# A change to a kernel

A Trainium2 kernel in Tile. Each change is traced through the code before it is run; then its result is given, and at the end why.

## The inputs

From the reference program:

~~~python
D_MODEL = 1024
BATCH = 1
SEQ = 2048
DEPTH = 1
RMS_EPS = 1e-6
N_BRANCH = 3
S5_WIDTH = D_MODEL // 2
S5_GROUP = 16
S5_GROUPS = S5_WIDTH // S5_GROUP
S5_STATE = 64
S5_STEP_MIN = 1e-3
S5_STEP_MAX = 1e-1
ATT_HEAD_DIM = 64
ATT_PAIRS = ((128, 1), (512, 4), (2048, 16))
ATT_HEADS_PER_GROUP = 4
ATT_HEADS = len(ATT_PAIRS) * ATT_HEADS_PER_GROUP
ATT_WIDTH = ATT_HEADS * ATT_HEAD_DIM
ATT_OUT_WIDTH = ATT_HEADS_PER_GROUP * ATT_HEAD_DIM
ATT_BLOCK = 128
SSD_HEAD_DIM = 64
SSD_WIDTH = 3 * D_MODEL // 4
SSD_HEADS = SSD_WIDTH // SSD_HEAD_DIM
SSD_GROUPS = 2
SSD_STATE = 128
SSD_CONV = 4
SSD_CHUNK = 128
SSD_CONV_DIM = SSD_WIDTH + 2 * SSD_GROUPS * SSD_STATE
SSD_DT_MIN = 1e-3
SSD_DT_MAX = 1e-1
IN_SPLITS = (S5_WIDTH, S5_WIDTH,
             ATT_WIDTH, ATT_WIDTH, ATT_WIDTH, ATT_OUT_WIDTH,
             SSD_CONV_DIM, SSD_HEADS, SSD_WIDTH,
             N_BRANCH * D_MODEL)
IN_WIDTH = sum(IN_SPLITS)
kernel_name = "hybrid_s5_dilated_attn_ssd_gated_merge"
~~~

The reference program's inputs, by name, type and shape:

~~~text
x: float32 [1, 2048, 1024]
norm_w: float32 [1, 1024]
w_in: float32 [1, 1024, 8716]
s5_a_re: float32 [1, 32, 64]
s5_a_im: float32 [1, 32, 64]
s5_log_step: float32 [1, 32]
s5_b_re: float32 [1, 32, 64, 16]
s5_b_im: float32 [1, 32, 64, 16]
s5_c_re: float32 [1, 32, 16, 64]
s5_c_im: float32 [1, 32, 16, 64]
s5_d: float32 [1, 512]
s5_glu_w: float32 [1, 512, 512]
s5_glu_b: float32 [1, 512]
q_norm_w: float32 [1, 64]
k_norm_w: float32 [1, 64]
conv_w: float32 [1, 4, 1280]
conv_b: float32 [1, 1280]
dt_bias: float32 [1, 12]
ssd_a_log: float32 [1, 12]
ssd_d: float32 [1, 12]
ssd_norm_w: float32 [1, 768]
proj_a: float32 [1, 512, 1024]
proj_b: float32 [1, 256, 1024]
proj_c: float32 [1, 768, 1024]
w_out: float32 [1, 1024, 1024]
~~~

## The kernel

This version passes the check below. Parts that the changes do not touch are left out, as marked.

~~~python
import math
from contextlib import ExitStack
import concourse.bass as bass
import concourse.tile as tile
from concourse import bacc as _bacc
from concourse import mybir
from concourse.bass_utils import run_bass_kernel_spmd
from concourse.masks import make_identity
F32 = mybir.dt.float32
F32R = mybir.dt.float32r
BF16 = mybir.dt.bfloat16
I32 = mybir.dt.int32
# ... lines 13 to 16 left out
S = 2048
D = 1024
P = 128
KT = D // P
EPS = 1e-6
C_UA, C_ZA, C_Q, C_K, C_V, C_ZB = 0, 512, 1024, 1792, 2560, 3328
C_XBC, C_DT, C_ZC, C_G = 3584, 4864, 4876, 5644
# ... lines 24 to 30 stand in the diff
        self.nc, self.pool, self.shape, self.bufs, self.n = nc, pool, list(shape), bufs, 0
    def t(self, dt=F32):
        self.n += 1
        return self.pool.tile(self.shape, dt, name=f"sm{self.shape[-1]}_{self.n}", tag=f"sm{self.shape[-1]}", bufs=self.bufs)
    def poly(self, x, cs):
        nc = self.nc
        p = self.t()
        nc.vector.tensor_scalar(p, x, cs[0], cs[1], op0=ALU.mult, op1=ALU.add)
# ... lines 39 to 45 left out
        nc.vector.tensor_scalar(k, x, scale, 12582912.0, op0=ALU.mult, op1=ALU.add)
# ... lines 47 to 132 left out
class Hybrid:
    def __init__(self, tc, A, out):
        self.tc, self.nc, self.A, self.out = tc, tc.nc, A, out
    def setup(self, ctx):
        tc, nc, A = self.tc, self.nc, self.A
        self.cst = ctx.enter_context(tc.tile_pool(name="cst", bufs=1))
        self.ps = ctx.enter_context(tc.tile_pool(name="ps", bufs=1, space=PSUM))
        def dram(name, shape):
            return tc.dram_tile(shape, F32, name=name)
# ... lines 142 to 144 left out
        self.o_d = [dram(f"o_d{g}", [S, 4, 66]) for g in range(3)]
# ... lines 146 to 149 left out
        self.xs_d = dram("xs_d", [S, 768])
        self.bm_d = dram("bm_d", [S, 256])
        self.bmT_d = dram("bmT_d", [256, S])
        self.cmT_d = dram("cmT_d", [256, S])
        self.g_d = dram("g_d", [3 * D, S])
        self.ks_d = dram("ks_d", [16, 32, 240])
        self.y5_d = dram("y5_d", [512, 8, 256])
        self.ya_d = dram("ya_d", [512, 8, 256])
        self.yb_d = dram("yb_d", [256, S])
        self.yc_d = dram("yc_d", [768, S])
        self.hT_d = dram("hT_d", [P, KT, 1024])
        self.nw = self.cst.tile([P, KT], F32, name="nw")
        nc.sync.dma_start(self.nw, A["norm_w"][0].rearrange("(k p) -> p k", p=P))
        self.tab_d = dram("tab_d", [P, 8, 4 * TABW])
        self.rho_d = dram("rho_d", [P, 32])
        self.p1_d = dram("p1_d", [P, 32, P])
        self.o1_d = dram("o1_d", [P, 32, P])
# ... lines 167 to 172 stand in the diff
        self.nhalf = c.tile([P, 16], F32, name="nhalf")
        nc.gpsimd.memset(self.nhalf, -0.5)
        self.dtb = c.tile([P, 16, 12], F32, name="dtb")
    def consts(self):
        nc, A, c = self.nc, self.A, self.cst
# ... lines 178 to 215 left out
        nc.gpsimd.tensor_scalar(out, ss, scale, eps, op0=ALU.mult, op1=ALU.add)
        nc.gpsimd.tensor_tensor(out, out, self.nhalf[:, :n], op=ALU.pow)
    def mmps(self, shape, name):
        return self.ps.tile(shape, F32, name=name, tag="mm", bufs=3)
    def ct(self, name, shape, dt=F32, tag=None, bufs=1):
        return self.jp.tile(list(shape), dt, name=name, tag=tag or name, bufs=bufs)
    def sct(self, name, shape, dt=F32, tag=None, bufs=1):
        return self.sp.tile(list(shape), dt, name=name, tag=tag or name, bufs=bufs)
    def cps(self, shape, name):
        return self.ps.tile(shape, F32, name=name, tag="c", bufs=5)
    def quad(self, name):
        return tuple(self.hp.tile([P, 4, 512], F32R, name=f"{name}_{x}", tag=x, bufs=4) for x in ("hi", "lo"))
    def hT_tiles(self, tb):
        quads = [self.quad(f"hT{tb}_{b}") for b in range(2)]
        self.hT[tb] = [tuple(q[:, k, :] for q in qs) for qs in quads for k in range(4)]
# ... lines 231 to 236 left out
    def norm_tile(self, tt, xh, w=None):
# ... lines 238 to 258 left out
        self.nc.scalar.activation(hi, src, AF.Copy, scale=nw)
        self.nc.vector.scalar_tensor_tensor(lo, src, nw, hi.bitcast(F32), op0=ALU.mult, op1=ALU.subtract)
    def a0(self):
        nc = self.nc
        xs = [self.load_x(tt) for tt in range(2)]
# ... lines 264 to 268 left out
        raw = self.wload("q0_0", [(C_Q, 256)])
        xs += [self.load_x(tt) for tt in range(2, 4)]
        for tt in range(8):
# ... lines 272 to 280 left out
    def a0_early(self):
        nc = self.nc
        for tt in range(8, 16):
            for b, pt in enumerate(self.norm_tile(tt, self.load_x(tt))):
                e = self.ev(f"xe{tt}_{b}", (P, 4, P))
                nc.scalar.copy(e, pt)
                nc.sync.dma_start(self.hT_d[:, b * 4:b * 4 + 4, (tt - 8) * P:(tt - 7) * P], e)
            yield
    def a0_late(self, tb):
        nc = self.nc
        self.hT_tiles(tb)
        for k, (hi, lo) in enumerate(self.hT[tb]):
# ... lines 293 to 298 stand in the diff
        raw = self.wp.tile([P, KT, 268], F32, name=f"wr_{name}", tag="wr", bufs=1)
        w = A["w_in"][0].rearrange("(k p) c -> p k c", p=P)
        o = 0
        for c0, m in specs:
            nc.sync.dma_start(raw[:, :, o:o + m], w[:, :, c0:c0 + m])
            o += m
        return raw, n
    def wtile(self, name, specs):
        return self.wsplit(name, *self.wload(name, specs))
    def wsplit(self, name, raw, n):
# ... lines 309 to 311 left out
            h = self.wp.tile([P, 2, 268], F32R, name=f"wh_{name}_{j}", tag="wh", bufs=6)
            l = self.wp.tile([P, 2, 268], F32R, name=f"wl_{name}_{j}", tag="wl", bufs=6)
# ... lines 314 to 319 left out
    def tok_unit(self, wt, tb, tt, n, ps):
        nc = self.nc
        t = slice(tt * P, (tt + 1) * P)
        for kt in range(KT):
            hi, lo = self.hT[tb][kt]
            wh, wl = wt[0][kt // 2][:, kt % 2, :n], wt[1][kt // 2][:, kt % 2, :n]
# ... lines 326 to 328 left out
    def ch_unit(self, wt, tb, m, ps):
        nc = self.nc
        c = slice(m * P, (m + 1) * P)
        for kt in range(KT):
            hi, lo = self.hT[tb][kt]
            wh, wl = wt[0][kt // 2][:, kt % 2, c], wt[1][kt // 2][:, kt % 2, c]
            nc.tensor.matmul(ps, wh, hi, start=kt == 0, stop=False)
            nc.tensor.matmul(ps, wh, lo, start=False, stop=False)
            nc.tensor.matmul(ps, wl, hi, start=False, stop=kt == KT - 1)
# ... lines 338 to 340 left out
    def ev(self, name, shape=(P, 512)):
        return self.gp.tile(list(shape), F32, name=name, tag="ev", bufs=9)
    def main_qkv(self, half):
# ... lines 344 to 346 left out
        for kind, g in units:
            c0 = {"q": C_Q, "k": C_K, "v": C_V, "z": C_ZB}[kind] + 256 * g
            dst = {"q": self.q_d, "k": self.k_d, "v": self.v_d, "z": [self.zb_d]}[kind][g]
            wt = self.first_w if half == 0 and c0 == C_Q else self.wtile(f"{kind}{g}_{half}", [(c0, 256)])
# ... lines 351 to 365 left out
    def head_norm(self, nm, ps, e):
# ... lines 367 to 369 left out
        nc.scalar.copy(e, ps)
# ... lines 371 to 374 left out
        nc.vector.tensor_mul(e8, e8,
                             ss[:, 1, :].unsqueeze(2).to_broadcast([P, 8, 64]))
    def silu2(self, nm, z, out, zin=None):
        nc = self.nc
        t = self.ev(f"t_{nm}", tuple(z.shape))
        nc.scalar.activation(t, z, AF.Tanh, scale=0.5)
        nc.vector.scalar_tensor_tensor(out, t, 1.0, z if zin is None else zin, op0=ALU.add, op1=ALU.mult)
# ... lines 382 to 387 stand in the diff
                    r0 = (u % 2) * 256 + m * P
                    nm = f"uz{u}_{m}_{tb}"
                    ps = self.mmps([P, 512], f"ps_{nm}")
                    self.ch_unit(wt, tb, m, ps)
                    e = self.ev(f"e_{nm}", (P, 8, 64))
                    ev = e.rearrange("p j c -> p c j")
                    pv = ps.rearrange("p (c j) -> p c j", j=8)
                    if u < 2:
                        nc.scalar.copy(ev, pv)
                        dst = self.ua_d
                    else:
                        t = self.ev(f"t_{nm}")
                        nc.scalar.activation(t, ps, AF.Tanh, scale=0.5)
                        nc.vector.scalar_tensor_tensor(ev, t.rearrange("p (c j) -> p c j", j=8), 1.0, pv,
                                                       op0=ALU.add, op1=ALU.mult)
                        dst = self.za_d
                    nc.sync.dma_start(dst[r0:r0 + P, :, tb * 64:(tb + 1) * 64], e)
                    yield
# ... lines 406 to 411 stand in the diff
                ct = u * 2 + m
                for tb in (2 * half, 2 * half + 1):
                    ps = self.mmps([P, 512], f"ps_xbc{ct}_{tb}")
                    self.ch_unit(wt, tb, m, ps)
                    flow.append(self.conv(ct, tb, ps))
                    for c in reversed(flow):
                        next(c, None)
# ... lines 419 to 421 left out
            for _ in c:
                pass
# ... lines 424 to 430 stand in the diff
            nc.vector.tensor_copy(xb[:, 0:3], self.halo[:, ct, :])
        nc.scalar.copy(xb[:, 3:515], ps)
        nc.gpsimd.tensor_copy(self.halo[:, ct, :], xb[:, 512:515])
        acc = self.ev(f"ac_{nm}")
        cw = self.convw
        nc.scalar.activation(acc, ps, AF.Identity, scale=cw[:, ct, 3:4], bias=cw[:, ct, 4:5])
        for k in range(3):
            nc.vector.scalar_tensor_tensor(acc, xb[:, k:k + 512], cw[:, ct, k:k + 1], acc,
                                           op0=ALU.mult, op1=ALU.add)
        yield
        t = self.ev(f"t_{nm}")
# ... lines 442 to 444 left out
        t0 = tb * 512
# ... lines 446 to 454 left out
        yt = self.ev(f"yt_{nm}", (P, 4, P))
        nc.scalar.copy(yt, pt)
        d, c0 = (self.xs_d, ct * P) if ct < 6 else (self.bm_d, (ct - 6) * P)
        nc.sync.dma_start(d[t0:t0 + 512, c0:c0 + P].rearrange("(i p) c -> p i c", p=P), yt)
    def main_dtz(self, half):
        nc = self.nc
        wt = self.wtile(f"dt_{half}", [(C_DT, 268)])
        for tb in (2 * half, 2 * half + 1):
            for pr in range(2):
# ... lines 464 to 470 left out
                nc.sync.dma_start(self.out_rows(self.zc_d, tb, pr)[:, :, 0:256], e)
                yield
        for u in range(1, 3):
            wt = self.wtile(f"zc{u}_{half}", [(C_ZC + u * 256, 256)])
            for tb in (2 * half, 2 * half + 1):
                for pr in range(2):
                    nm = f"zc{u}_{tb}_{pr}"
                    ps = self.mmps([P, 2, 256], f"ps_{nm}")
                    for a in range(2):
                        self.tok_unit(wt, tb, pr * 2 + a, 256, ps[:, a, :])
                    e = self.ev(f"e_{nm}", (P, 2, 256))
# ... lines 482 to 505 stand in the diff
            order = [(0, n) for n in range(8 * half, 8 * half + 8)]
        elif g == 1:
            order = [(r, n) for r in range(4) for n in (2 * half, 2 * half + 1)]
        else:
            order = [(r, 0) for r in range(16)]
        blocks = [self.AttBlock(self, g, r, n) for r, n in order]
        prev = {}
        nb = len(blocks)
        for k in range(-2, nb):
            if k + 2 < nb:
                blocks[k + 2].load(prev)
            if 0 <= k + 1 < nb:
                blocks[k + 1].heads(prev)
            if k >= 0:
                blocks[k].weights()
            yield
            if 0 <= k + 1 < nb:
                blocks[k + 1].scores()
            if k >= 0:
                blocks[k].values()
            yield
    class AttBlock:
        def __init__(self, par, g, r, n):
            self.h, self.nc, self.g, self.r, self.n = par, par.nc, g, r, n
# ... lines 530 to 536 stand in the diff
            h, n = self.h, self.n
            self.qb, self.kb, self.vb = (self.fetch(w, s, n) for w, s in
                                         (("qb", h.q_d), ("kb", h.k_d), ("vb", h.v_d)))
            self.kp = None
            if n and (self.r, n - 1) not in chain:
                self.kp, self.vp = self.fetch("kp", h.k_d, n - 1), self.fetch("vp", h.v_d, n - 1)
            chain[(self.r, n)] = self
        def flip(self, what, blk, pt, col):
# ... lines 545 to 547 left out
            t = h.ct(f"{what}{self.nm}", [P, 2, P], tag="akT" if col else "aqT", bufs=4 if col else 2)
# ... lines 549 to 553 left out
        def heads(self, chain):
# ... lines 555 to 558 left out
            if self.n:
                if self.kp is None:
                    b = chain[(self.r, self.n - 1)]
                    pv = (b.kT, b.vb)
                else:
                    pv = (self.flip("kpT", self.kp, self.h.cps([P, 2, P], f"akp{self.nm}"), 1), self.vp)
                self.parts.insert(0, (0, *pv))
        def scores(self):
            h_, nc, nm, parts = self.h, self.nc, self.nm, self.parts
# ... lines 568 to 574 stand in the diff
                    for j in range(2):
                        sl = slice(j * 64, j * 64 + 64)
                        nc.tensor.matmul(ss[j][:, hp, w - off, :], self.qT[sl, hp, :], kk[sl, hp, :],
                                         start=True, stop=True)
            for h in range(4):
                nc.vector.tensor_tensor_reduce(out=sm[:, h], in0=ss[h % 2][:, h // 2], in1=h_.amask[:, off:, :],
                                               scale=1.0, scalar=-3.0e38, op0=ALU.add, op1=ALU.max,
                                               accum_out=ob[:, h, 65:66])
            nc.vector.tensor_scalar(ml, ob[:, :, 65], -1.0, None, op0=ALU.mult)
            for h in range(4):
                nc.scalar.activation(sm[:, h], sm[:, h], AF.Exp, bias=ml[:, h:h + 1], accum_out=ob[:, h, 64:65])
        def weights(self):
            h_, nc, nm = self.h, self.nc, self.nm
            self.pT = []
            for i in range(len(self.parts)):
                t = h_.ct(f"pT{nm}_{i}", [P, 4, P], tag="apT", bufs=3)
                pp = h_.cps([P, 4, P], f"ap{nm}_{i}")
                for h in range(4):
                    nc.tensor.transpose(pp[:, h, :], self.sm[:, h, i, :], h_.ident)
                if i:
                    nc.scalar.copy(t, pp)
                else:
                    nc.vector.tensor_copy(t, pp)
                self.pT.append(t)
        def values(self):
            h_, nc, nm = self.h, self.nc, self.nm
            po = h_.cps([P, 4, 64], f"ao{nm}")
            for h in range(4):
                for i, (_, _, vv) in enumerate(self.parts):
                    nc.tensor.matmul(po[:, h, :], self.pT[i][:, h, :], vv[:, h * 64:(h + 1) * 64],
                                     start=i == 0, stop=i == len(self.parts) - 1)
            nc.vector.tensor_copy(self.ob[:, :, 0:64], po)
            nc.sync.dma_start(h_.o_d[self.g].rearrange("(n i r) h c -> n r i h c", i=P, r=DIL[self.g])[self.n, self.r],
                              self.ob)
    def merge(self):
# ... lines 610 to 643 stand in the diff
    def ssd_dt(self, half, pool):
        nc = self.nc
        hp = self.hpar
        sm = Small(nc, pool, [P, 96], 7)
        t8 = slice(half * 8, half * 8 + 8)
        def v(a):
            return a.rearrange("p (t h) -> p t h", h=12)
        if half == 0:
            Small(nc, pool, [P, 12]).exp(hp[:, 1, :], out=hp[:, 3, :])
            yield
        x = sm.t()
        nc.vector.tensor_add(v(x), self.dtb[:, t8, :], hp[:, 0, :].unsqueeze(1).to_broadcast([P, 8, 12]))
        c = self.cst
        self.dt = c.tile([P, 96], F32, name=f"dt{half}", tag="dt", bufs=2)
        adt = c.tile([P, 96], F32, name=f"adt{half}", tag="adt", bufs=1)
        sm.softplus(x, out=self.dt)
        yield
        nc.vector.scalar_tensor_tensor(v(adt), v(self.dt), -1.0,
                                       hp[:, 3, :].unsqueeze(1).to_broadcast([P, 8, 12]),
                                       op0=ALU.mult, op1=ALU.mult)
        self.ahl = c.tile([P, 2, 96], F32, name=f"ahl{half}", tag="ahl", bufs=2)
        hi = c.tile([P, 96], F32R, name=f"ahi{half}", tag="ahi", bufs=1)
        nc.vector.tensor_copy(hi, adt)
        nc.vector.tensor_copy(self.ahl[:, 0, :], hi.bitcast(F32))
        nc.vector.tensor_sub(self.ahl[:, 1, :], adt, hi.bitcast(F32))
        ps = self.cps([P, 3, 96], f"acs{half}")
        for i, m in enumerate((self.tle, self.tgt, self.ones)):
            nc.tensor.matmul(ps[:, i, :], m, adt, start=True, stop=True)
        self.edc = c.tile([P, 3, 96], F32, name=f"edc{half}", tag="edc", bufs=2)
        nc.scalar.activation(self.edc, ps, AF.Exp)
# ... lines 674 to 697 stand in the diff
        nc.gpsimd.tensor_mul(hd(xdt), hd(xs), hb(dt))
        nc.gpsimd.tensor_mul(hd(xs), hd(xs), hb(self.hpar[:, 2, :]))
        xdd = self.sct(f"sxdd{ch}", [P, 768], tag="sxdd", bufs=1)
        nc.gpsimd.tensor_mul(hd(xdd), hd(xdt), hb(edc[:, 1, :]))
        gps = self.cps([P, 2, P], f"sg{ch}")
        for g in range(2):
            nc.tensor.matmul(gps[:, g, :], bT[:, g, :], cT[:, g, :], start=True, stop=True)
        gm = self.sct(f"sgm{ch}", [P, 2, P], tag="sgm", bufs=1)
        nc.vector.tensor_mul(gm, gps, self.tle.unsqueeze(1).to_broadcast([P, 2, P]))
        yield
        y = xs
        for g in range(2):
            gc = slice(g * 384, (g + 1) * 384)
            ms = []
            for s in range(2):
# ... lines 713 to 722 left out
                m = self.sct(f"sm_{ch}_{h0}", [P, 3, P], tag="smm", bufs=3)
                nc.scalar.activation(m, dps, AF.Exp)
                nc.vector.tensor_mul(m, m, gm[:, g, :].unsqueeze(1).to_broadcast([P, 3, P]))
                ms.append(m)
                yield
            yd = self.cps([P, 384], f"syd{ch}_{g}")
            for j in range(6):
                h = g * 6 + j
                nc.tensor.matmul(yd[:, j * 64:j * 64 + 64], ms[j // 3][:, j % 3, :], xdt[:, h * 64:(h + 1) * 64],
                                 start=True, stop=True)
# ... lines 733 to 739 stand in the diff
            nc.vector.tensor_add(y[:, gc], y[:, gc], yd)
            if ch < 15:
                sp = self.cps([P, 384], f"ssp{ch}_{g}")
                nc.tensor.matmul(sp, bm[:, g * P:(g + 1) * P], xdd[:, gc], start=True, stop=True)
                st = self.state[:, gc]
                if ch:
                    nc.gpsimd.tensor_mul(hd(st), hd(st),
                                         edc[:, 2, g * 6:g * 6 + 6].unsqueeze(2).to_broadcast([P, 6, 64]))
                    nc.vector.tensor_add(st, st, sp)
# ... lines 749 to 754 stand in the diff
        self.rsqrt(ss[:, 1:2], ss[:, 0:1], 1, 1.0 / 768, 4.0 * EPS)
        nc.vector.tensor_scalar(y, y, ss[:, 1:2], None, op0=ALU.mult)
        yt = z.rearrange("p (k t) -> p k t", t=P)
        for b in range(2):
            pt = self.cps([P, 3, P], f"spt{ch}_{b}")
            for j in range(3):
                k = b * 3 + j
                nc.tensor.transpose(pt[:, j, :], y[:, k * P:(k + 1) * P], self.ident)
# ... lines 763 to 768 stand in the diff
        prm = self.ct("s5prm", [P, 3, 32])
        ld = self.ct("s5ld", [32, 2, 2, 64])
        for i, w in enumerate(("s5_a_re", "s5_a_im")):
            for j in range(2):
                nc.sync.dma_start(ld[:, i, j, :], A[w][0])
        nc.sync.dma_start(prm[:, 2, :], A["s5_log_step"].partition_broadcast(P))
        pt = self.cps([P, 2, 32], "s5pt")
# ... lines 776 to 779 left out
        def put(off, wd, src):
            nc.sync.dma_start(self.tab_d[:, :, off * 4:(off + wd) * 4], src)
# ... lines 782 to 857 left out
        for i, w in enumerate(("s5_c_re", "s5_c_im")):
            src = A[w][0].rearrange("(b g) i p -> (g i) b p", g=8)
# ... lines 860 to 871 left out
        for lev in range(2):
# ... lines 873 to 876 left out
            pr, pi = cs, sn
# ... lines 878 to 925 left out
        nc, A = self.nc, self.A
        v, gp = nc.vector, nc.gpsimd
# ... lines 928 to 987 left out
    def s5(self):
        nc = self.nc
        v, gp = nc.vector, nc.gpsimd
        rho = self.ct("s5rho", [P, 32])
        nc.sync.dma_start(rho, self.rho_d)
        def load(b):
            gs = slice(b * 4, b * 4 + 4)
            def t4(name, src, shape=(P, 4, P)):
# ... lines 996 to 1004 left out
            wt = t4("w", self.wt_d[:, gs], (P, 4, 2, 256))
            t0 = t4("t0", None)
# ... lines 1007 to 1011 left out
        lo, hi = slice(0, 64), slice(64, 128)
        for b in range(8):
            u, p1, wt, t0, o1 = todo.pop()
            yt = self.ct(f"s5y{b}", [P, 4, 256], tag="s5y", bufs=1)
# ... lines 1016 to 1048 left out
    def s5_glu(self):
        nc, A = self.nc, self.A
        v, gp = nc.vector, nc.gpsimd
# ... lines 1052 to 1060 left out
        for j in range(8):
            def rows(d):
                return d[:, j, :].rearrange("(t p) c -> p t c", p=P)
            def t4(name, dt=F32, bufs=1):
# ... lines 1065 to 1090 left out
            v.scalar_tensor_tensor(q, q, 1.0, za, op0=ALU.add, op1=ALU.mult)
            nc.sync.dma_start(rows(self.ya_d), q)
    def out_weights(self):
        nc, A = self.nc, self.A
        for j in range(20):
            if j < 4:
                src, k, scale = A["proj_a"], j, 0.125
            elif j < 6:
                src, k, scale = A["proj_b"], j - 4, 0.5
            elif j < 12:
# ... lines 1101 to 1119 stand in the diff
        yh, yl = [], []
        for kt in range(12):
            if kt % 4 == 0:
                hq, lq = self.quad(f"fy{tb}_{kt}")
            y = self.ev(f"fy{tb}_{kt}")
            if kt < 4:
                nc.sync.dma_start(y.rearrange("p (j c) -> p j c", j=8),
                                  self.ya_d[kt * P:(kt + 1) * P, :, tb * 64:(tb + 1) * 64])
                src = y.rearrange("p (j c) -> p c j", j=8)
            else:
                d, k = (self.yb_d, kt - 4) if kt < 6 else (self.yc_d, kt - 6)
                nc.sync.dma_start(y, d[k * P:(k + 1) * P, tb * 512:(tb + 1) * 512])
                src = y
            h, l = hq[:, kt % 4, :], lq[:, kt % 4, :]
            hv, lv = h, l
            if kt < 4:
                hv, lv = (a.rearrange("p (c j) -> p c j", j=8) for a in (h, l))
            nc.scalar.copy(hv, src)
            nc.vector.tensor_sub(lv, src, hv.bitcast(F32))
            yh.append(h)
            yl.append(l)
        return yh, yl
# ... lines 1142 to 1146 left out
    def final(self):
        nc, A, ep = self.nc, self.A, self.ep
        for tb in range(4):
# ... lines 1150 to 1152 left out
            for dt in range(8):
# ... lines 1154 to 1156 left out
                for b, (k0, k1) in enumerate(((0, 4), (4, 6), (6, 12))):
                    gt = self.ev(f"fg{nm}_{b}")
# ... lines 1159 to 1172 left out
                    h, l = (ep.tile([P, 512], F32R, name=f"fm{nm}_{x}", tag=f"m{x}", bufs=4) for x in ("hi", "lo"))
# ... lines 1174 to 1178 left out
            for cg in range(4):
                nm = f"{tb}_{cg}"
                W = self.fw(f"fo{nm}", self.wo_d[cg], 8, 256)
                def rows(d, pr):
                    r0 = tb * 512 + pr * 256
                    return d[0, r0:r0 + 256, cg * 256:(cg + 1) * 256].rearrange("(a p) c -> p a c", p=P)
                pss = [self.mmps([P, 2, 256], f"op{nm}_{pr}") for pr in range(2)]
                for a, ks in ([(0, range(7)), (2, range(7)), (0, [7]), (2, [7])] if cg == 0 else
                              [(0, range(8)), (2, range(8))]) + [(1, range(8)), (3, range(8))]:
                    ps = pss[a // 2][:, a % 2, :]
                    t = slice(a * P, (a + 1) * P)
                    for k in ks:
                        nc.tensor.matmul(ps, mh[k][:, t], W[k][0], start=k == 0, stop=False)
# ... lines 1192 to 1198 stand in the diff
                    nc.sync.dma_start(rows(self.out, pr), x)
                yield
    def main(self):
        first = []
        for half, order in enumerate(((self.main_qkv, self.main_dtz, self.main_xbc, self.main_uz, self.main_gates),
                                      (self.main_uz, self.main_qkv, self.main_dtz, self.main_xbc, self.main_gates))):
            for f in order:
                first.append((f, half))
        def early(gen, n):
            for _ in range(n):
                yield next(gen)
        def chain(*gens):
            for g in gens:
                yield from g
# ... lines 1213 to 1225 left out
        def open_pool(name):
            st = ExitStack()
            return st, st.enter_context(self.tc.tile_pool(name=name, bufs=1, side="right"))
        def run(jobs, until):
            nonlocal u
            adv = steps(jobs)
            while u < until:
                if next(units, 0) is None:
                    u += 1
                    adv(u)
                else:
                    break
            adv(10 ** 6)
        def all_units():
            for k, (f, half) in enumerate(first):
# ... lines 1241 to 1243 left out
                elif k == 5:
                    self.a0_late(3)
                yield from f(half)
        u, units = 0, all_units()
        st, self.jp = open_pool("jp0")
        run([(self.s5_setup(), 18, 2, 38)], 40)
# ... lines 1250 to 1278 stand in the diff
        for k, _ in enumerate(self.final()):
            if k % 3 == 0:
                next(merge, None)
            if k < 28:
                for _ in range(2 if k % 2 == 0 else 1):
                    next(ssd, None)
# ... lines 1285 to 1292 stand in the diff
        with ExitStack() as ctx:
# ... lines 1294 to 1301 stand in the diff
_INS = ["x", "norm_w", "w_in", "s5_a_re", "s5_a_im", "s5_log_step", "s5_b_re", "s5_b_im", "s5_c_re", "s5_c_im",
        "s5_d", "s5_glu_w", "s5_glu_b", "q_norm_w", "k_norm_w", "conv_w", "conv_b", "dt_bias", "ssd_a_log",
        "ssd_d", "ssd_norm_w", "proj_a", "proj_b", "proj_c", "w_out"]
# ... lines 1305 to 1317 left out
~~~

## The check

Each version is built for the chip and then run in the instruction-level simulator with its race detector on. The run must end, and the outputs must be finite and agree with the reference within bounds. A version can fail by a data race, a semaphore race, a deadlock, NaN or inf, wrong values, a read of memory that it has not written, or a refusal by the build. The simulator fills memory that was never written with NaN and refuses most reads of bytes that still belong to an earlier tile. Tile gives a tile its slot at its first write; tiles of one tag take their slots in the order in which the code first writes them, while other ready work may be reordered; a deadlock over slots is found when the kernel is built.

## Change 1, to the kernel above

~~~diff
--- before.py
+++ after.py
@@ -24,7 +24,7 @@
 DIL = (1, 4, 16)
 NEG = -1.0e30
 TABW = 162
-ATTEND = 256
+ATTEND = 250
 S5END = 196
 class Small:
     def __init__(self, nc, pool, shape, bufs=12):
@@ -167,6 +167,8 @@
         self.wt_d = dram("wt_d", [P, 32, 2, 256])
         self.pw_d = dram("pw_d", [8, P, 2, 12, P])
         self.wo_d = dram("wo_d", [4, P, 2, 8, 256])
+        self.gw_d = dram("gw_d", [12, 7, P, 2 * 512])
+        self.sum_d = dram("sum_d", [2, 4, P, 512])
         c = self.cst
         self.ident = c.tile([P, P], F32, name="ident")
         make_identity(nc, self.ident)
@@ -293,6 +295,16 @@
             e = self.ev(f"xl{tb}_{k}")
             nc.sync.dma_start(e, self.hT_d[:, k, (tb - 2) * 512:(tb - 1) * 512])
             self.put_hT(k, e, hi, lo)
+    def left_pool(self, name):
+        st = ExitStack()
+        self.left.append(st)
+        return st.enter_context(self.tc.tile_pool(name=name, bufs=1))
+    def close_left(self):
+        self.left.pop().close()
+    def room_for_sums(self, half):
+        self.close_left()
+        self.xq = self.left_pool(f"xq{half}")
+        self.wp = self.left_pool(f"wq{half}")
     def wload(self, name, specs):
         nc, A = self.nc, self.A
         n = sum(s[1] for s in specs)
@@ -382,6 +394,8 @@
     def main_uz(self, half):
         nc = self.nc
         for u in range(4):
+            if half == 0 and u == 2:
+                self.room_for_sums(half)
             wt = self.wtile(f"uz{u}_{half}", [(u * 256, 256)])
             for tb in (2 * half, 2 * half + 1):
                 for m in range(2):
@@ -406,6 +420,8 @@
     def main_xbc(self, half):
         nc = self.nc
         flow = []
+        if half:
+            self.room_for_sums(half)
         for u in range(5):
             wt = self.wtile(f"xbc{u}_{half}", [(C_XBC + u * 256, 256)])
             for m in range(2):
@@ -424,7 +440,7 @@
     def conv(self, ct, tb, ps):
         nc = self.nc
         nm = f"cv{ct}_{tb}"
-        xb = self.gp.tile([P, 515], F32, name=f"xb_{nm}", tag="xb", bufs=3)
+        xb = self.gp.tile([P, 528], F32, name=f"xb_{nm}", tag="xb", bufs=4)
         if tb == 0:
             nc.gpsimd.memset(xb[:, 0:3], 0.0)
         else:
@@ -482,24 +498,151 @@
                     self.silu2(nm, ps, e)
                     nc.sync.dma_start(self.out_rows(self.zc_d, tb, pr)[:, :, u * 256:(u + 1) * 256], e)
                     yield
+    def sums(self, half):
+        nc = self.nc
+        v, gp = nc.vector, nc.gpsimd
+        t0, t1 = self.hT[2 * half], self.hT[2 * half + 1]
+        self.S = {}
+        for i in (1, 2):
+            self.S[i] = tuple(self.xq.tile([P, 4, 512], F32R, name=f"S{i}_{half}_{x}") for x in ("hi", "lo"))
+        for k in range(4):
+            a = {}
+            for nm, (hi, lo) in (("11", t0[k]), ("12", t0[4 + k]), ("21", t1[k]), ("22", t1[4 + k])):
+                a[nm] = self.ev(f"a{nm}_{half}_{k}")
+                gp.tensor_add(a[nm], hi.bitcast(F32), lo.bitcast(F32))
+            s1, s2, s3, s4 = a["22"], self.ev(f"s2_{half}_{k}"), a["21"], a["12"]
+            v.tensor_add(s1, a["21"], a["22"])
+            v.tensor_sub(s2, s1, a["11"])
+            v.tensor_sub(s3, a["11"], a["21"])
+            v.tensor_sub(s4, a["12"], s2)
+            nc.sync.dma_start(self.sum_d[0, k], s3)
+            nc.sync.dma_start(self.sum_d[1, k], s4)
+            for i, x in ((1, s1), (2, s2)):
+                self.split(x, self.S[i][0][:, k, :], self.S[i][1][:, k, :])
+            yield
+    def split(self, x, hi, lo):
+        self.nc.scalar.copy(hi, x)
+        self.nc.vector.tensor_sub(lo, x, hi.bitcast(F32))
+    def late_sums(self, half):
+        nc = self.nc
+        t1 = self.hT[2 * half + 1]
+        q3 = tuple(self.wp.tile([P, 4, 512], F32R, name=f"S3_{half}_{x}") for x in ("hi", "lo"))
+        for i, dst in ((1, t1[0:4]), (0, [tuple(q[:, k, :] for q in q3) for k in range(4)])):
+            for k in range(4):
+                e = self.ev(f"sl{half}_{i}_{k}")
+                nc.sync.dma_start(e, self.sum_d[i, k])
+                self.split(e, *dst[k])
+            self.S[4 if i else 3] = dst
+        for i in (1, 2):
+            self.S[i] = [tuple(q[:, k, :] for q in self.S[i]) for k in range(4)]
+    def op_tile(self, name):
+        return self.wp.tile([P, 2, 4, P], F32R, name=name, tag="sw", bufs=5)
+    def ops_made(self, u):
+        nc = self.nc
+        w = self.A["w_in"][0].rearrange("(k p) c -> p k c", p=P)
+        raw = {}
+        for i, j in ((0, 0), (0, 1), (1, 1), (1, 0)):
+            t = self.gp.tile([P, 528], F32, name=f"gr{u}_{i}{j}", tag="xb", bufs=4)
+            raw[i, j] = t[:, 0:512].rearrange("p (k c) -> p k c", c=P)
+            c0 = C_G + u * 256 + j * P
+            nc.sync.dma_start(raw[i, j], w[:, i * 4:i * 4 + 4, c0:c0 + P])
+        b11, b12, b21, b22 = raw[0, 0], raw[0, 1], raw[1, 0], raw[1, 1]
+        def diff(i, a, b):
+            t = self.ev(f"gt{u}_{i}", (P, 4, P))
+            nc.gpsimd.tensor_sub(t, a, b)
+            return t
+        def put(p, x):
+            t = self.op_tile(f"gw{u}_{p}")
+            self.split(x, t[:, 0], t[:, 1])
+            nc.sync.dma_start(self.gw_d[u, p - 1], t.bitcast(F32).rearrange("p x k c -> p (x k c)"))
+            return t
+        yield 1, put(1, b11)
+        t1 = diff(1, b12, b11)
+        yield 5, put(5, t1)
+        t2 = diff(2, b22, t1)
+        yield 6, put(6, t2)
+        yield 3, put(3, b22)
+        yield 2, put(2, b21)
+        t3 = diff(3, b22, b12)
+        t4 = diff(4, b21, t2)
+        yield 7, put(7, t3)
+        yield 4, put(4, t4)
+    def ops_read(self, u):
+        for p in (1, 5, 6, 3, 2, 7, 4):
+            t = self.op_tile(f"gw{u}_{p}")
+            self.nc.sync.dma_start(t.bitcast(F32).rearrange("p x k c -> p (x k c)"), self.gw_d[u, p - 1])
+            yield p, t
     def main_gates(self, half):
         nc = self.nc
+        self.close_left()
+        self.wp = self.left_pool(f"wg{half}")
+        tb = (2 * half, 2 * half + 1)
+        order = []
         for u in range(12):
-            wt = self.wtile(f"g{u}_{half}", [(C_G + u * 256, 256)])
-            order = [(m, tb) for m in range(2) for tb in (2 * half, 2 * half + 1)]
-            if u == 11:
-                order = [(m, tb) for tb in (2 * half, 2 * half + 1) for m in range(2)]
-            for i, (m, tb) in enumerate(order):
-                nm = f"g{u}_{m}_{tb}"
-                if u == 11 and i == 2 and half == 0:
+            order += [(u, p) for p in ((1, 5) if u < 11 else (1, 2, 5))]
+            if u:
+                order.append((u - 1, 4))
+            order += [(u, p) for p in ((6, 3, 2, 7) if u < 11 else (6, 3, 7, 4))]
+        gens = [(self.ops_read if half else self.ops_made)(u) for u in range(12)]
+        got = {}
+        def weights(u, p):
+            while (u, p) not in got:
+                q, t = next(gens[u])
+                got[u, q] = t
+            return got[u, p]
+        weights(0, 1)
+        weights(0, 5)
+        self.late_sums(half)
+        t0, t1 = self.hT[tb[0]], self.hT[tb[1]]
+        opnd = {1: t0[0:4], 2: t0[4:8], 4: t1[4:8], 5: self.S[1], 6: self.S[2], 7: self.S[3], 3: self.S[4]}
+        bank, e = {}, {}
+        def put(u, b, m, src, dst):
+            nc.scalar.activation(dst, src, AF.Tanh, scale=0.5)
+            nc.sync.dma_start(self.g_d[(u * 2 + m) * P:(u * 2 + m + 1) * P, tb[b] * 512:(tb[b] + 1) * 512], dst)
+        def keep(u, nm, ps):
+            e[nm] = self.ev(f"g{nm}{u}_{half}")
+            nc.scalar.copy(e[nm], ps)
+        for n, (u, p) in enumerate(order):
+            w = weights(u, p)
+            for x in order[n + 1:n + 4]:
+                weights(*x)
+            nm = f"g{u}_{half}"
+            if p == 1:
+                bank[u, "x"] = self.mmps([P, 512], f"psx_{nm}")
+            elif p == 5:
+                bank["z"] = self.mmps([P, 512], f"psz_{nm}")
+            elif p == 2:
+                bank["w"] = self.cps([P, 512], f"psw_{nm}")
+            ps = bank["z"] if p in (5, 3) else bank["w"] if p == 2 else bank[u, "x"]
+            for k, (hi, lo) in enumerate(opnd[p]):
+                wh, wl = w[:, 0, k, :], w[:, 1, k, :]
+                nc.tensor.matmul(ps, wh, hi, start=k == 0 and p in (1, 2, 5), stop=False, skip_group_check=True)
+                nc.tensor.matmul(ps, wh, lo, start=False, stop=False, skip_group_check=True)
+                nc.tensor.matmul(ps, wl, hi, start=False, stop=k == 3 and p in (2, 3, 4), skip_group_check=True)
+            if p == 1:
+                keep(u, f"x{u % 2}", ps)
+            elif p == 5:
+                keep(u, f"z{u % 2}", ps)
+            elif p == 6:
+                keep(u, "q", ps)
+            elif p == 4:
+                d = self.ev(f"g21_{nm}")
+                put(u, 1, 0, ps, d)
+            else:
+                d, b, m = {3: (e.get("q"), 0, 1), 2: (e.get(f"x{u % 2}"), 0, 0), 7: (e.get(f"z{u % 2}"), 1, 1)}[p]
+                nc.vector.tensor_add(d, d, ps)
+                put(u, b, m, d, d)
+            if u == 11 and p == 2:
+                if half:
+                    self.ysplit = [self.load_y(0)]
+                else:
                     self.a0_late(2)
-                elif u == 11 and i == 2:
-                    self.ysplit = [self.load_y(0)]
-                ps = self.mmps([P, 512], f"ps_{nm}")
-                self.ch_unit(wt, tb, m, ps)
-                e = self.ev(f"e_{nm}")
-                nc.scalar.activation(e, ps, AF.Tanh, scale=0.5)
-                nc.sync.dma_start(self.g_d[(u * 2 + m) * P:(u * 2 + m + 1) * P, tb * 512:(tb + 1) * 512], e)
+            if n == len(order) - 1:
+                self.close_left()
+                self.close_left()
+                if half == 0:
+                    self.wp = self.left_pool("wp1")
+            if n % 7 in (1, 3, 5, 6):
                 yield
     def attention(self, g, half):
         if g == 0:
@@ -530,7 +673,7 @@
             self.nm = f"{g}_{r}_{n}"
         def fetch(self, what, src, i):
             tag = "av" if what[0] == "v" else "aq"
-            t = self.h.ct(f"{what}{self.nm}", [P, 256], tag=tag, bufs=5 if tag == "av" else 4)
+            t = self.h.ct(f"{what}{self.nm}", [P, 256], tag=tag, bufs=4)
             self.nc.sync.dma_start(t, src[self.g].rearrange("(n i r) c -> n r i c", i=P, r=DIL[self.g])[i, self.r])
             return t
         def load(self, chain):
@@ -568,7 +711,7 @@
             np_, off = len(parts), 2 - len(parts)
             sm = self.sm = h_.ct(f"sm{nm}", [P, 4, np_, P], tag="asm", bufs=2)
             ml = h_.ct(f"ml{nm}", [P, 4], tag="aml", bufs=2)
-            ob = self.ob = h_.ct(f"ob{nm}", [P, 4, 66], tag="aob", bufs=3)
+            ob = self.ob = h_.ct(f"ob{nm}", [P, 4, 66], tag="aob", bufs=2)
             ss = [h_.cps([P, 2, np_, P], f"as{nm}_{j}") for j in range(2)]
             for hp in range(2):
                 for w, kk, _ in parts:
@@ -610,34 +753,39 @@
         nc = self.nc
         for tt in range(16):
             rows = slice(tt * P, (tt + 1) * P)
-            o = self.mp.tile([P, 3, 4, 66], F32, name=f"mo{tt}", tag="mo", bufs=2)
+            ta, tz = (self.gp.tile([P, 528], F32, name=f"mo{x}{tt}", tag="xb", bufs=4) for x in "ab")
+            oa = ta.rearrange("p (g h c) -> p g h c", g=2, h=4)
+            oc = tz[:, 0:264].rearrange("p (h c) -> p h c", h=4)
+            o = [oa[:, 0], oa[:, 1], oc]
             for g in range(3):
-                nc.sync.dma_start(o[:, g], self.o_d[g][rows])
-            zb = self.mp.tile([P, 4, 64], F32, name=f"mz{tt}", tag="mz", bufs=1)
+                nc.sync.dma_start(o[g], self.o_d[g][rows])
+            zb = tz[:, 264:520].rearrange("p (h d) -> p h d", d=64)
             nc.sync.dma_start(zb, self.zb_d[rows].rearrange("t (h d) -> t h d", d=64))
-            sc = self.mp.tile([P, 3, 3, 4], F32, name=f"msc{tt}", tag="msc", bufs=2)
+            sc = self.gp.tile([P, 3, 3, 4], F32, name=f"msc{tt}", tag="msc", bufs=2)
             w, wl, mx, den = sc[:, 0], sc[:, 1], sc[:, 2, 0, :], sc[:, 2, 1, :]
-            nc.vector.tensor_max(mx, o[:, 0, :, 65], o[:, 1, :, 65])
-            nc.vector.tensor_max(mx, mx, o[:, 2, :, 65])
-            nc.vector.tensor_sub(w, o[:, :, :, 65], mx.unsqueeze(1).to_broadcast([P, 3, 4]))
+            nc.vector.tensor_max(mx, o[0][:, :, 65], o[1][:, :, 65])
+            nc.vector.tensor_max(mx, mx, o[2][:, :, 65])
+            nc.vector.tensor_sub(w[:, 0:2], oa[:, :, :, 65], mx.unsqueeze(1).to_broadcast([P, 2, 4]))
+            nc.vector.tensor_sub(w[:, 2], oc[:, :, 65], mx)
             nc.scalar.activation(w, w, AF.Exp)
-            nc.vector.tensor_mul(wl, w, o[:, :, :, 64])
+            nc.vector.tensor_mul(wl[:, 0:2], w[:, 0:2], oa[:, :, :, 64])
+            nc.vector.tensor_mul(wl[:, 2], w[:, 2], oc[:, :, 64])
             nc.vector.tensor_add(den, wl[:, 0], wl[:, 1])
             nc.vector.tensor_add(den, den, wl[:, 2])
             nc.vector.reciprocal(den, den)
             nc.vector.tensor_mul(w, w, den.unsqueeze(1).to_broadcast([P, 3, 4]))
-            y = self.mp.tile([P, 4, 64], F32, name=f"my{tt}", tag="my", bufs=1)
-            t = self.mp.tile([P, 4, 64], F32, name=f"mt{tt}", tag="mt", bufs=1)
+            yt2 = self.ev(f"my{tt}", (P, 2, 4, 64))
+            y, t = yt2[:, 0], yt2[:, 1]
             for g in range(3):
                 wb = w[:, g].unsqueeze(2).to_broadcast([P, 4, 64])
-                nc.vector.tensor_mul(t if g else y, o[:, g, :, 0:64], wb)
+                nc.vector.tensor_mul(t if g else y, o[g][:, :, 0:64], wb)
                 if g:
                     nc.vector.tensor_add(y, y, t)
             nc.vector.tensor_mul(y, y, zb)
             pt = self.cps([P, 2, P], f"mp{tt}")
             for j in range(2):
                 nc.tensor.transpose(pt[:, j, :], y.rearrange("p h d -> p (h d)")[:, j * P:(j + 1) * P], self.ident)
-            yt = self.mp.tile([P, 2, P], F32, name=f"myt{tt}", tag="myt", bufs=1)
+            yt = self.ev(f"myt{tt}")[:, 0:256].rearrange("p (j t) -> p j t", j=2)
             nc.scalar.copy(yt, pt)
             nc.sync.dma_start(self.yb_d[:, rows].rearrange("(j p) t -> p j t", p=P), yt)
             yield
@@ -674,24 +822,30 @@
         yield
     def ssd(self, half):
         nc = self.nc
+        got = self.ssd_load(half * 8)
         for ch in range(half * 8, half * 8 + 8):
-            yield from self.ssd_chunk(ch, slice((ch % 8) * 12, (ch % 8) * 12 + 12))
-    def ssd_chunk(self, ch, hs):
+            got = yield from self.ssd_chunk(ch, slice((ch % 8) * 12, (ch % 8) * 12 + 12), got)
+    def ssd_load(self, ch):
+        nc = self.nc
+        rows = slice(ch * P, (ch + 1) * P)
+        xs = self.sct(f"sx{ch}", [P, 768], tag="sx", bufs=2)
+        nc.sync.dma_start(xs, self.xs_d[rows])
+        bm = self.sct(f"sb{ch}", [P, 256], tag="sb", bufs=1)
+        nc.sync.dma_start(bm, self.bm_d[rows])
+        bT = self.sct(f"sbt{ch}", [P, 2, P], tag="sbt", bufs=1)
+        nc.sync.dma_start(bT, self.bmT_d[:, rows].rearrange("(g n) t -> n g t", n=P))
+        cT = self.sct(f"sct{ch}", [P, 2, P], tag="sct", bufs=2)
+        nc.sync.dma_start(cT, self.cmT_d[:, rows].rearrange("(g n) t -> n g t", n=P))
+        return xs, bm, bT, cT
+    def ssd_chunk(self, ch, hs, got):
         nc = self.nc
         rows = slice(ch * P, (ch + 1) * P)
         def hb(a):
             return a.unsqueeze(2).to_broadcast([P, 12, 64])
         def hd(a):
             return a.rearrange("p (h d) -> p h d", d=64)
-        xs = self.sct(f"sx{ch}", [P, 768], tag="sx", bufs=2)
-        nc.sync.dma_start(xs, self.xs_d[rows])
-        bm = self.sct(f"sb{ch}", [P, 256], tag="sb", bufs=2)
-        nc.sync.dma_start(bm, self.bm_d[rows])
-        bT = self.sct(f"sbt{ch}", [P, 2, P], tag="sbt", bufs=2)
-        nc.sync.dma_start(bT, self.bmT_d[:, rows].rearrange("(g n) t -> n g t", n=P))
-        cT = self.sct(f"sct{ch}", [P, 2, P], tag="sct", bufs=2)
-        nc.sync.dma_start(cT, self.cmT_d[:, rows].rearrange("(g n) t -> n g t", n=P))
-        z = self.sct(f"sz{ch}", [P, 768], tag="sz", bufs=2)
+        xs, bm, bT, cT = got
+        z = self.sct(f"sz{ch}", [P, 768], tag="sz", bufs=1)
         nc.sync.dma_start(z, self.zc_d[rows])
         dt, ahl, edc = self.dt[:, hs], self.ahl[:, :, hs], self.edc[:, :, hs]
         xdt = self.sct(f"sxd{ch}", [P, 768], tag="sxd", bufs=1)
@@ -733,7 +887,7 @@
             if ch:
                 yo = self.cps([P, 384], f"syo{ch}_{g}")
                 nc.tensor.matmul(yo, cT[:, g, :], self.state[:, gc], start=True, stop=True)
-                yt = self.sct(f"sy{ch}_{g}", [P, 384], tag="sy", bufs=1)
+                yt = self.ev(f"sy{ch}_{g}")[:, 0:384]
                 nc.vector.tensor_mul(hd(yt), hd(yo),
                                      edc[:, 0, g * 6:g * 6 + 6].unsqueeze(2).to_broadcast([P, 6, 64]))
                 nc.gpsimd.tensor_add(y[:, gc], y[:, gc], yt)
@@ -749,6 +903,7 @@
                 else:
                     nc.scalar.copy(st, sp)
             yield
+        nxt = self.ssd_load(ch + 1) if ch % 8 < 7 else None
         nc.vector.tensor_mul(y, y, z)
         ss = self.sct(f"sss{ch}", [P, 2], tag="sss", bufs=2)
         nc.scalar.activation(z, y, AF.Square, accum_out=ss[:, 0:1])
@@ -763,6 +918,7 @@
             nc.scalar.copy(yt[:, b * 3:b * 3 + 3, :], pt)
         nc.sync.dma_start(self.yc_d[:, rows].rearrange("(k p) t -> p k t", p=P), yt)
         yield
+        return nxt
     def s5_setup(self):
         nc, A = self.nc, self.A
         sm = Small(nc, self.jp, [P, 32])
@@ -1101,19 +1257,20 @@
                 src, k, scale = A["proj_c"], j - 6, self.snw[:, j - 6:j - 5]
             else:
                 src, k, scale = A["w_out"], j - 12, 0.5
-            raw = self.ct(f"ow{j}", [P, D], tag="ow", bufs=2)
-            nc.sync.dma_start(raw, src[0, k * P:(k + 1) * P, :])
-            hl = self.ct(f"owh{j}", [P, 2, D], F32R, tag="owh", bufs=2)
-            nc.scalar.activation(hl[:, 0], raw, AF.Copy, scale=scale)
-            nc.vector.scalar_tensor_tensor(hl[:, 1], raw, scale, hl[:, 0].bitcast(F32),
-                                           op0=ALU.mult, op1=ALU.subtract)
-            for x in range(2):
-                if j < 12:
-                    dst = self.pw_d[:, :, x, j, :].rearrange("t p c -> p t c")
-                    nc.sync.dma_start(dst, hl[:, x].bitcast(F32).rearrange("p (t c) -> p t c", c=P))
-                else:
-                    dst = self.wo_d[:, :, x, j - 12, :].rearrange("t p c -> p t c")
-                    nc.sync.dma_start(dst, hl[:, x].bitcast(F32).rearrange("p (t c) -> p t c", c=256))
+            for q in range(2):
+                raw = self.ev(f"ow{j}_{q}")
+                nc.sync.dma_start(raw, src[0, k * P:(k + 1) * P, q * 512:q * 512 + 512])
+                hl = [self.gp.tile([P, 512], F32R, name=f"ow{x}{j}_{q}", tag="ev", bufs=9) for x in "hl"]
+                nc.scalar.activation(hl[0], raw, AF.Copy, scale=scale)
+                nc.vector.scalar_tensor_tensor(hl[1], raw, scale, hl[0].bitcast(F32),
+                                               op0=ALU.mult, op1=ALU.subtract)
+                for x in range(2):
+                    if j < 12:
+                        d, c = self.pw_d[q * 4:q * 4 + 4, :, x, j, :], P
+                    else:
+                        d, c = self.wo_d[q * 2:q * 2 + 2, :, x, j - 12, :], 256
+                    nc.sync.dma_start(d.rearrange("t p c -> p t c"),
+                                      hl[x].bitcast(F32).rearrange("p (t c) -> p t c", c=c))
             yield
     def load_y(self, tb):
         nc = self.nc
@@ -1192,7 +1349,7 @@
                         nc.tensor.matmul(ps, mh[k][:, t], W[k][1], start=False, stop=False)
                         nc.tensor.matmul(ps, mlo[k][:, t], W[k][0], start=False, stop=k == 7)
                 for pr in range(2):
-                    x = self.gp.tile([P, 515], F32, name=f"ox{nm}_{pr}", tag="xb", bufs=3)
+                    x = self.gp.tile([P, 528], F32, name=f"ox{nm}_{pr}", tag="xb", bufs=4)
                     x = x[:, 0:512].rearrange("p (a c) -> p a c", a=2)
                     nc.sync.dma_start(x, rows(A["x"], pr))
                     nc.vector.tensor_add(x, x, pss[pr])
@@ -1250,29 +1407,26 @@
         st.close()
         ssd0, early0 = self.ssd(0), self.a0_early()
         st, self.jp = open_pool("jp1")
-        run([(chain(self.attention(0, 0), self.attention(1, 0)), 40, 41, 80), (self.s5_tables(), 40, 41, 80),
-             (self.ssd_dt(0, self.jp), 3, 73, 80)], 82)
+        run([(chain(self.attention(0, 0), self.attention(1, 0)), 40, 41, 79), (self.s5_tables(), 40, 41, 79),
+             (self.ssd_dt(0, self.jp), 3, 73, 79)], 80)
         st.close()
-        s1, self.sp = open_pool("sp0")
-        s2, self.jp = open_pool("jp1w")
-        run([(ssd0, 64, 83, 135), (early0, 8, 86, 122), (self.out_weights(), 20, 88, 134)], 136)
-        s2.close()
-        s1.close()
+        run([(self.sums(0), 4, 81, 87)], 88)
+        st, self.sp = open_pool("sp0")
+        run([(ssd0, 64, 89, 135), (early0, 8, 90, 124), (self.out_weights(), 20, 92, 134)], 136)
+        st.close()
         st, self.jp = open_pool("jp2")
         run([(self.s5(), 42, 153, 180)], 180)
         st.close()
         st, self.jp = open_pool("jp2g")
         run([(self.s5_glu(), 25, 181, S5END)], S5END)
         st.close()
-        self.late = [None, None]
-        self.late[0], self.sp = open_pool("sp1")
         st, self.jp = open_pool("jp3")
-        ssd, merge = chain(self.ssd_dt(1, self.sp), self.ssd(1)), self.merge()
+        ssd, merge = self.ssd(1), self.merge()
         run([(chain(self.attention(0, 1), self.attention(1, 1), self.attention(2, 1)), 72, S5END + 2, ATTEND),
-             (early(ssd, 12), 12, 236, ATTEND)], ATTEND)
+             (self.sums(1), 4, 206, 222), (self.ssd_dt(1, self.jp), 2, 222, 232)], ATTEND)
         st.close()
-        self.late[1], self.mp = open_pool("mp")
-        run([(early(merge, 4), 4, ATTEND, 272), (early(ssd, 6), 6, ATTEND, 272)], 10 ** 6)
+        self.late, self.sp = open_pool("sp1")
+        run([(early(merge, 4), 4, ATTEND + 4, 272), (early(ssd, 16), 16, ATTEND, 272)], 10 ** 6)
         self.rest = [merge, ssd]
     def last(self):
         merge, ssd = self.rest
@@ -1285,8 +1439,7 @@
             if k == 30:
                 for _ in (*merge, *ssd):
                     pass
-                self.late[1].close()
-                self.late[0].close()
+                self.late.close()
     def build(self):
         tc, nc, A = self.tc, self.nc, self.A
         self.hT = {}
@@ -1294,8 +1447,9 @@
             self.setup(ctx)
             self.hp = ctx.enter_context(tc.tile_pool(name="hp", bufs=1))
             self.gp = ctx.enter_context(tc.tile_pool(name="gp", bufs=1))
-            with tc.tile_pool(name="wp", bufs=1) as self.wp:
-                self.main()
+            self.left = []
+            self.wp = self.left_pool("wp")
+            self.main()
             self.fp = ctx.enter_context(tc.tile_pool(name="fp", bufs=1))
             self.ep = ctx.enter_context(tc.tile_pool(name="ep", bufs=1))
             self.last()
~~~

### Trace

1. Inventory.
- `ATTEND` becomes 250. DRAM gains `gw_d` and `sum_d`.
- `left_pool`, `close_left` and `room_for_sums` make the weight pool a stack.
- `main_uz` and `main_xbc` open `xq`/`wq`.
- `conv`: tag `xb` becomes [P,528] with 4 slots.
- `sums`, `late_sums`, `ops_made`, `ops_read` and `main_gates` compute the gates with seven products. They touch tags `ev`, `sw`, `xb`, `mm`, `c` and the hT quads.
- Attention: `av` 5→4 slots, `aob` 3→2.
- `merge` moves to `xb`/`ev`/`msc`.
- `ssd` loads one chunk ahead, with `sb`, `sbt` and `sz` at one slot; `sy` moves to `ev`.
- `out_weights` moves to `ev`; `ox` is resized. `main`, `last` and `build` are rescheduled.

2. Is the algebra right? With A11, A12 = `t0[0:4]`, `t0[4:8]` and A21, A22 from `t1`: s1=A21+A22, s2=s1−A11, s3=A11−A21, s4=A12−s2. The in-place order is safe, since s1 reads `a["21"]` before it becomes s3. Weights: t1=B12−B11, t2=B22−t1, t3=B22−B12, t4=B21−t2.
Bank x: P1, then P1+P6 (kept as `q`), then +P7, then +P4. Bank z: P5 (kept), then +P3. Bank w: P2.
Outputs: x+P2 = C11; q+(P5+P3) = C12; z+(P1+P6+P7) = C22; bank x after P4 = C21, with the sign of t4 absorbed. The `(b, m)` pairs (0,0), (0,1), (1,1), (1,0) match. Values hold.

3. Do accumulation bits survive? `start=k == 0 and p in (1, 2, 5)` opens each bank once. The Trainium skill says `first_mm` clears the whole bank in the written quadrants; x, z and w are separate [P,512] fp32 tiles, one bank each. The intermediate reads by `keep` are synchronised by Tile, the skill says that hardware allows such a read mid-group, and every matmul into these banks carries `skip_group_check=True`. Closed.

4. `mm` has 3 slots. At (u,5) x(u−1), x(u) and z(u) live; z(u−1) ended at (u−1,3). For u=11, z comes after `w`, and x10 lives until (10,4): again three. Fits.

5. `sw` has 5 slots. Normally the current operand plus three ahead makes four. For u=11, `weights(11,2)` is first asked for at n=(10,2) and runs the generator through 5, 6, 3, 2. First-write order is 10:2, 10:7, 11:1, 11:5, 11:6, 11:3, 11:2, 10:4, 11:7, 11:4. Does it lock? 11:3 needs 10:2 used, 11:2 needs 10:7 used, 10:4 needs 11:1 used. Then 11:5, 11:6, 11:3, 11:2, 10:4 fill the slots, and (11,2) runs next and frees one for 11:7. None of the awaited products needs a later tile, so there is no cycle.

6. `xb` in `ops_made`: four raw tiles per u. t3 and t4, the last readers of b12 and b21 bar the puts, are made on the advance to 7; the next u starts at (u+1,1), after (u,7) in the order. Four slots suffice. Half 1 uses `ops_read`, so merge's two `xb` tiles do not compete with it.

7. `ev`, 9 slots. In the gates x, z, q, t2 and t4 of one u make about five; `out_weights` adds three at a time and frees them. `sums` holds five (four a's and s2) inside one step; in half 1 it runs among conv stages holding a few. Some conv lines are left out; the printed ones hold `acc` over a yield and then make `t`, which points to about three held. Under nine as far as shown.

8. hT quads, 4 slots per tag. `late_sums` overwrites `t1[0:4]` (A21) with s4; A21's readers, the projections and `sums`, come earlier. At (11,2) the last reads of `t0` are done, since u=11 puts 2 second. `a0_late(2)` takes two quads: free.
In half 1 `load_y(0)` takes three; the third waits for S4, read by (11,3), later in code. Does (11,3) need anything behind that wait? It needs z kept (an `ev` slot). y8..y11 hold four slots and z, q and g21 fit in the other five; the copy into the third quad is not ready and other ScalarE work may go first. Not a cycle.

9. Who writes `yb_d` before `load_y(0)`? Four merge steps are needed. Counting units: half 0 ends at 136; half 1's uz, qkv, dtz and xbc end at 224. The 84 products yield 48 times. Before n=77 there are 40+4=44 yields, unit 268. Merge is paced as 4 steps over 254..272; the `steps` body is left out. The old kernel read after 46 yields (unit 270) with steps over 256..272. A spread with step j at start+j·length/4 gives 268 there, and 267.5 here, within 268. Tight, but consistent with pacing that worked.

10. Pool lifetimes. Half 0: unit 81 closes `wp` and opens `xq0`, `wq0`, and `sums(0)` starts at 81; gates close `wq0`, open `wg0`, then close both and open `wp1`. Half 1: `main_xbc` opens at 205, `sums(1)` starts at 206. The final two closes leave the stack empty before `fp`. `jp1` closes at 80, before `xq0` opens. Stack order holds.

11. `av` with 4: attention(1,1) alternates blocks with and without `vp`. Loading the third block wants five tiles: A0.vb, A0.vp, B0.vb, A1.vb, A1.vp. A1.vp waits for `values` of block 0, which needs only older tiles, so it resolves. In a group 0 chain four live at once. `aob` with 2: ob(k) and ob(k+1) overlap, ob(k+2) follows the store of k.

12. SSD: `bm` and `bT` of ch are last read in the chunk's matmuls, before `ssd_load(ch + 1)`. `z` is refilled after `yc_d`'s store by tile wait. `ssd_dt(1)` has two yields for half 1 and two steps; `self.dt` for half 0 is last read by 135. Eight yields a chunk, 64 in all; 16+42=58, the rest drained at k=30. Chunks 8..15 start after 250, past xbc's end at 224.

13. Shapes and legality. 2·4·66=528; 264+256=520. `gw_d[u, p-1]` is [P,1024], matching 2·4·128. GpSimd touches SBUF only in the new adds and subs. `out_weights` slices 4·128 and 2·256 per 512 columns, matching. The names `gw{u}_{p}` repeat across halves; `Small` tiles repeat the same way (`sm96_1`).

14. Space: hp 64 KiB, gp about 27, `xq` 32, `wg` 36 (S3 16 plus sw 20), and `jp3` near 33 KiB give about 192 KiB, plus constants not fully shown, against about 208. A full total cannot be formed.

15. Forecast: no step ends in a failure. The riskiest new access is `load_y(0)` reading the fourth merged tile of `yb_d`, closed by `(early(merge, 4), 4, ATTEND + 4, 272)` reaching its fourth step by 268. Residual risks are the unseen constants in SBUF and slot pressure at u=11. A pass is the likelier outcome.

Verdict before the run: it passes the check (chance of passing: 72 in 100).

### Result

The version passed the check. It also gave the right result on a Trainium2 chip.

## Why change 1 passed

A near version was refused by the build:

~~~text
ValueError: Not enough space for pool "jp2" with 48.1875 kb per partition, max_allocated=0 in MemoryType.SB. There was 35.8125 kb per partition left
  Pool allocated at kernel.py:1384
  line 1468, in kernel: Hybrid(tc, aps, out).build()
  line 1445, in build: with ExitStack() as ctx:
~~~

From that version to this one:

~~~diff
--- before.py
+++ after.py
@@ -617,7 +617,7 @@
             for k, (hi, lo) in enumerate(opnd[p]):
                 wh, wl = w[:, 0, k, :], w[:, 1, k, :]
-                nc.tensor.matmul(ps, wh, hi, start=k == 0 and p in (1, 2, 5), stop=False)
-                nc.tensor.matmul(ps, wh, lo, start=False, stop=False)
-                nc.tensor.matmul(ps, wl, hi, start=False, stop=k == 3)
+                nc.tensor.matmul(ps, wh, hi, start=k == 0 and p in (1, 2, 5), stop=False, skip_group_check=True)
+                nc.tensor.matmul(ps, wh, lo, start=False, stop=False, skip_group_check=True)
+                nc.tensor.matmul(ps, wl, hi, start=False, stop=k == 3 and p in (2, 3, 4), skip_group_check=True)
             if p == 1:
                 keep(u, f"x{u % 2}", ps)
@@ -638,10 +638,11 @@
                 else:
                     self.a0_late(2)
-            if n % 7 in (1, 3, 5, 6) and n < 84:
+            if n == len(order) - 1:
+                self.close_left()
+                self.close_left()
+                if half == 0:
+                    self.wp = self.left_pool("wp1")
+            if n % 7 in (1, 3, 5, 6):
                 yield
-        self.close_left()
-        self.close_left()
-        if half == 0:
-            self.wp = self.left_pool("wp1")
     def attention(self, g, half):
         if g == 0:
~~~

The place most easily broken is the hand-over at unit 136. `main_gates(0)` holds `xq0` and `wg0`, and `run` stops once `u` reaches 136, leaving the generator suspended at its last `yield`. Only afterwards does `open_pool("jp2")` run.

`order` has 6+70+8 = 84 entries. Its last index, 83, has 83 % 7 = 6, so a yield falls there; the near version's `n < 84` was always true. There, both `close_left` calls stood after the loop and would run only on the next resume, so `jp2` was requested with both pools open. The message says 48.1875 KiB were wanted and 35.8125 were left.

Here `if n == len(order) - 1:` closes both and opens `wp1` before that yield. From the printed tiles, `xq0` is 32 KiB and `wg0` 36 (S3 16, `sw` 20). `wp1` later needs 8576 + 12·2144 = 34304 bytes, 33.5 KiB. That returns 34.5 KiB, about 70.3 in all, and `jp2` fits. The deciding rule comes from code and message: a pool's space stays taken until its close executes, and a suspended generator has not executed it. The changed matmul flags play no part in this message; they alone were not run.

The trace in hindsight. The forecast was right. Step 10 came nearest: it lists "then close both and open `wp1`" but never asks on which side of the final yield the closes stand, so the real risk closed without its line. Step 14 adds space only for the `jp3` moment and leaves out `jp2`. Recounted and holding: 84 products with 48 yields, unit 268 at (11,2), 8 yields a chunk and 16+42 = 58, five tiles each for `av` and `sums`. Step 9 rested on the left-out body of `steps`, step 7 on left-out conv lines, step 14 on unseen constants. The pass settles the slot doubts of steps 5, 7, 8 and 11 and the fit of step 14.

To carry over. When a generator opens and closes pools and its driver stops after a fixed number of yields, check that each close whose space the next pool needs stands before the last yield counted, and add up the space for the pool opened right after that stop.
